# A change to a kernel

A Trainium2 kernel in raw Bass. Each change is traced through the code before it is run; then its result is given, and at the end why.

## The inputs

From the reference program:

~~~python
D_MODEL = 2048
BATCH = 1
SEQ = 512
DEPTH = 1
DEC_BATCH = 1
DEC_SEQ = 64
PAST_LEN = 256
CHUNK = 64
N_META = 16
EPS = 1e-6
MLSTM_H = 8
MLSTM_DH = 128
MLSTM_W = MLSTM_H * MLSTM_DH
HGRN_H = 4
HGRN_DK = 128
HGRN_DV = 128
HGRN_W = HGRN_H * HGRN_DV
RWKV_H = 8
RWKV_DH = 64
RWKV_W = RWKV_H * RWKV_DH
RWKV_RANK_W = 64
RWKV_RANK_A = 64
RWKV_GN_EPS = 64e-5
N_BRANCH = 3
A_SIZES = (MLSTM_W, MLSTM_W, MLSTM_W, MLSTM_H, MLSTM_H, MLSTM_W, MLSTM_W)
B_SIZES = (HGRN_H * HGRN_DK, HGRN_H * HGRN_DK, HGRN_W, HGRN_W)
C_SIZES = (RWKV_W, RWKV_W, RWKV_W, RWKV_RANK_W, RWKV_RANK_A, RWKV_W)
G_SIZES = (D_MODEL,) * N_BRANCH
A_COLS = sum(A_SIZES)
B_COLS = sum(B_SIZES)
C_COLS = sum(C_SIZES)
G_COLS = sum(G_SIZES)
N_IN = A_COLS + B_COLS + C_COLS + G_COLS
kernel_name = 'hybrid_mlstm_hgrn2_rwkv7_stream_step'
~~~

The reference program's inputs, by name, type and shape:

~~~text
x_prompt: float32 [1, 512, 2048]
x_sample: float32 [1, 64, 2048]
state_mlstm_C: float32 [1, 1, 8, 128, 128]
state_mlstm_n: float32 [1, 1, 8, 128]
state_mlstm_m: float32 [1, 1, 8]
state_hgrn_S: float32 [1, 1, 4, 128, 128]
state_rwkv_S: float32 [1, 1, 8, 64, 64]
cache_rwkv_shift: float32 [1, 1, 1, 2176]
meta_tokens: float32 [16, 2048]
norm_pre: float32 [1, 2048]
norm_post: float32 [1, 2048]
w_in: float32 [1, 2048, 15504]
mlstm_b_i: float32 [1, 8]
mlstm_b_f: float32 [1, 8]
mlstm_norm: float32 [1, 1024]
hgrn_lb_logits: float32 [1, 512]
hgrn_norm: float32 [1, 512]
rwkv_mu: float32 [1, 2176]
rwkv_w0: float32 [1, 512]
rwkv_w_up: float32 [1, 64, 512]
rwkv_a0: float32 [1, 512]
rwkv_a_up: float32 [1, 64, 512]
rwkv_k_k: float32 [1, 512]
rwkv_k_a: float32 [1, 512]
rwkv_r_k: float32 [1, 512]
rwkv_gn_g: float32 [1, 512]
rwkv_gn_b: float32 [1, 512]
w_proj_a: float32 [1, 1024, 2048]
w_proj_b: float32 [1, 512, 2048]
w_proj_c: float32 [1, 512, 2048]
w_out: float32 [1, 2048, 2048]
~~~

## The kernel

This version passes the check below. Parts that the changes do not touch are left out, as marked.

~~~python
from contextlib import ExitStack
import numpy as np
import concourse.bass as bass
from concourse import mybir
F32 = mybir.dt.float32
F32R = mybir.dt.float32r
ALU = mybir.AluOpType
ACT = mybir.ActivationFunctionType
AX = mybir.AxisListType
P = 128
D = 2048
KT = D // P
# ... lines 13 to 16 left out
FULL_COLS = ((0, 320, 0), (320, T, 576))
QUERY_COLS = ((0, 320, 0), (320, KEPT, 576))
EVEN_COLS = ((0, KEPT // 2, 0), (KEPT // 2, KEPT, 512))
OUT_COLS = [(0, 320), (320, KEPT)]
OUT_ROWS = [[(0, 128), (128, 256), (256, 320)], [(320, 448), (448, KEPT)]]
C0 = NS + NM
NCH = 5
# ... lines 24 to 30 left out
LEVELS = 7
# ... lines 32 to 45 left out
SHORT = NH_A * (A_TILES - A_RUN) - PLAIN
# ... lines 47 to 65 left out
PRODUCTS = 7
# ... lines 67 to 72 left out
    last = [n for n in range(PRODUCTS * p + m) if row_slot(n // PRODUCTS, n % PRODUCTS) == row_slot(p, m)]
# ... lines 74 to 82 left out
    return np.array([j for j in range(P) if not (j >> lv) & 1])
def seconds(lv):
    return np.array([j for j in range(P) if (j >> lv) & 1])
def constants():
# ... lines 87 to 90 left out
    masks = {
        "causal": np.concatenate([(s <= t) & live] + [s <= t] * 4, 1),
        "before": np.concatenate([(s < t) & live] + [s < t] * 4, 1),
        "levels": np.concatenate([np.tile(m[0:64, 0:64], (2, 1)) for m in [level_mask(lv) for lv in range(LEVELS - 1)] + [s == t]], 1),
# ... lines 95 to 98 left out
    at = {}
    for group in (full, masks):
        cols = 0
# ... lines 102 to 105 left out
(FULL, MASKS), CONST_AT = constants()
# ... lines 107 to 114 left out
        self.base, self.per, self.i, self.j = base, per, i, j
# ... lines 116 to 134 left out
class Steps:
# ... lines 136 to 138 left out
    def after(self, i, step):
        return self.sem, i * len(self.names) + (self.names.index(step) + 1)
    def done(self, instruction, step):
        assert self.names[self.next % len(self.names)] == step, step
        self.next += 1
        return instruction.then_inc(self.sem, 1)
STEPS = {
# ... lines 146 to 154 left out
    "mlstm_vector": """
        scalars head_m n0 v_rows v_weighted decay_args probs state1 state2 state3 state4 states inside
        num den_size stats den den_inv aggr den_inv2 h_var h_scale h_unit n_out y""",
    "mlstm_scalar": """
        k_rows decays state_out""",
    "mlstm_tensor": """
        k_turned v_turned m_everywhere scores updates inside carried h_turned states_turned""",
    "mlstm_pool": """
        masked h_mean h_rstd""",
# ... lines 164 to 180 stand in the diff
        unit_blocks""",
    "hgrn_vector": """
        logit logit0 soft_inv softmax bound rest f1 f2 f3 f k log_copy log_sums end_args args0 scaled0 args1
        ends khat meta_from_zero masked7 scaled1 args2 masked0 scaled2 args3 masked1 scaled3 args4 masked2
        scaled4 args5 masked3 scaled5 args6 masked4 scaled6 masked5 masked6 state1 state2 state3 state4
        states z1 z2 gate o_unit y""",
    "hgrn_scalar": """
        soft log_f decay_exp end_exp exp0 exp1 k_rows exp2 exp3 exp4 exp5 v_rows exp6 o_sum0 o_sum1
        o_sum2 o_sum3 o_sum4 o_log o_rstd""",
    "hgrn_tensor": """
        pairs7 pairs0 k_turned pairs1 pairs2 pairs3 v_turned pairs4 pairs5 pairs6 updates outputs
# ... lines 192 to 251 left out
def build(nc, x_all, w_stream, full_in, masks_in, vecs_in, low_in, c0_in, hgrn_s0, rwkv_s0, norm_post,
          y_prompt, y_sample, c_p, n_p, m_p, hs_p, rs_p, sh_p, c_s, n_s, m_s, hs_s, rs_s, sh_s):
    ctx = ExitStack()
    with ctx:
        def sb(name, cols, dt=F32, rows=P):
            return ctx.enter_context(nc.sbuf_tensor(name, [rows, cols], dt))
        def sem(name):
            return ctx.enter_context(nc.semaphore(name))
# ... lines 260 to 267 left out
        masks = sb("masks", MASKS.shape[1], mybir.dt.bfloat16)
# ... lines 269 to 289 left out
        acc = [ctx.enter_context(nc.psum_tensor(f"acc{k}", [P, 1024], F32)) for k in range(2)]
        br = [ctx.enter_context(nc.psum_tensor(f"branch{k}", [P, 1024], F32)) for k in range(2)]
        bra, brb = br
        ident = full[:, CONST_AT["ident"][0]:CONST_AT["ident"][1]]
# ... lines 294 to 313 left out
        def halves(bank, n=HALF):
# ... lines 315 to 319 left out
        def shift_in(act, f, n, dst, tile_done, evac_done):
            act.wait_ge(tile_done, n + 1)
            src = acc[SLOT_OF(n)]
            f(dst[:, 1:NS + 1], src[:, 0:NS], ACT.Copy)
            f(dst[:, NS + 2:C0 + 2], src[:, 832:848], ACT.Copy)
            return f(split2(dst[:, C0 + 2:T + 2]), prompt_part(src), ACT.Copy).then_inc(evac_done, 1)
# ... lines 326 to 336 left out
        cv = Carver()
# ... lines 338 to 350 left out
        cv = Carver()
# ... lines 352 to 360 left out
        cv = Carver(10 * T)
# ... lines 362 to 382 left out
        at = 6 * KH * TH
        cv = Carver(at)
        S1, S2 = cv(D // 2), cv(D // 2)
        u5_row, u3_row = cv(TH), cv(TH)
        cv = Carver(n_scr - 4 * 2 * TH)
        assert cv.at >= mlstm_end
        corner_tmp = [cv(2 * TH, 2, TH) for _ in range(4)]
        cv = Carver(at + D)
# ... lines 391 to 393 left out
        cv = Carver()
# ... lines 395 to 400 left out
        cv = Carver()
# ... lines 402 to 414 left out
        cv = Carver(x1)
        behind_k = cv(1280, 10, 128)
        AT = cv(1280, 10, 128)
        KTm = cv(1280, 10, 128)
        UU = cv(640, 10, 64)
        VV = cv(640, 10, 64)
        W1 = cv(640, 10, 64)
        assert cv.at <= x2
        TKT = behind_k[:, 0:5, :]
        TV = AT[:, 0:5, :].rearrange("p a b -> p (a b)").rearrange("p (q v) -> p q v", q=10)
        ysb = UU[:, :, :].rearrange("p a b -> p (a b)")[:, 0:T]
# ... lines 426 to 434 stand in the diff
        cv = Carver()
        bq, bk, bv, bz, bez, bef, bep, AL, qhat, khat, EE = (cv(T) for _ in range(11))
        QK = [cv(T), cv(T)]
        PS = cv(5 * 128, 5, 128)
        PT = [cv(5 * 128, 5, 128)]
        PSD = cv(5 * 64, 5, 64)
        khtok = cv(5 * 128, 5, 128)
        vbtok = cv(5 * 128, 5, 128)
        BST = cv(7 * 128, 7, 128)
        on = PT[0]
# ... lines 445 to 447 left out
        cv = Carver(n_scr - KT * KEPT)
        YIN = cv(KT * KEPT, KT, KEPT)
        ZF = YIN
        EARLY = (n_scr - hgrn_end) // KEPT
        place = [(k - EARLY) % KT for k in range(KT)]
        cv = Carver()
# ... lines 454 to 457 left out
        cv = Carver()
# ... lines 459 to 489 left out
        A_ = {k: steps(k) for k in ("mlstm_vector", "mlstm_scalar", "mlstm_tensor", "mlstm_pool")}
        C_ = {k: steps(k) for k in ("rwkv_vector", "rwkv_scalar", "rwkv_tensor", "rwkv_pool")}
        B_ = {k: steps(k) for k in ("hgrn_vector", "hgrn_scalar", "hgrn_tensor")}
        A2 = {k: steps(k) for k in ("norm_rows_tensor", "norm_rows_scalar")}
        R_ = {k: steps(f"row_{k}") for k in ("hi", "lo", "sums", "products", "copies", "adds", "sigmoids", "gates")}
        T_ = {k: steps(f"corner_{k}") for k in ("sums", "hi", "early_lo", "late_lo")}
        T1_ = {k: steps(f"first_corner_{k}") for k in ("sums", "hi", "lo")}
# ... lines 497 to 501 left out
        P_ = {k: steps(k) for k in ("merge_vector", "merge_scalar", "merge_tensor")}
# ... lines 503 to 505 left out
        block = ctx.enter_context(nc.Block())
        @block.sync
        def _(sp):
            sp.dma_start(vecs[:, :], vecs_in).then_inc(vecs_here, 16)
            for t in range(5):
                for a, b, src in given(t, ROWS[t]):
                    sp.dma_start(xt[a:b, t, :], src).then_inc(x_here[t], 16)
# ... lines 513 to 516 left out
            sp.dma_start(masks[:, :], masks_in).then_inc(masks_here, 16)
            def next_load(n, back=0):
# ... lines 519 to 521 left out
                if isinstance(nxt, int):
                    src = w_stream[stream_of(nxt) - back]
                else:
                    src = w_stream[bass.ds(sp.snap(nxt + (SHORT - back)), 1)].rearrange("a p n -> (a p) n")
                sp.dma_start(wraw[:, s, :], src).then_inc(w_here[s], 16)
# ... lines 527 to 541 left out
            for i in range(NH_A):
                for j in range(A_RUN):
                    n = A_AT + A_RUN * i + j + 1
                    if (i, j) == (1, 0):
                        sp.wait_ge(x_lo, KT)
                        for m, part in enumerate(corner(KLO, THI)):
                            sp.dma_start(xsave[m], part.bitcast(F32)).then_inc(corner_saved, 16)
# ... lines 549 to 555 left out
            def quarter(p, q):
                src = w_stream[pair_tiles(p)[q // 2]][:, D // 2 * (q % 2):D // 2 * (q % 2) + D // 2]
                sp.dma_start(q_raw[q], src).then_inc(q_here[q], 16)
# ... lines 559 to 632 left out
            def load_rows(a, b, s):
                sp.dma_start(YIN[:, place[a]:place[a] + b - a, :], yspill[a:b].rearrange("k p t -> p k t")).then_inc(y_here[s], 16)
# ... lines 635 to 691 left out
            def old_rows(t, h):
                a, b = ROW_TILES[t][3:5]
                for lo, hi, src in given_rows(a, b):
                    sp.dma_start(OLD_ROWS[t][lo:hi, half_cols(h)], src[:, half_cols(h)]).then_inc(res_here[t], 16)
# ... lines 696 to 731 left out
        def _(pe):
            mm = nc.tensor.matmul
            turn = nc.tensor.transpose
# ... lines 735 to 783 left out
            first_stages[4].append(lambda: pe.wait_ge(lo_done, 1))
# ... lines 785 to 787 left out
            def turn_setup():
                pt, vt, at = S0["setup_tensor"], S0["setup_vector"], S0["setup_scalar"]
# ... lines 790 to 793 left out
            def setup_ends():
                pt, vt = S0["setup_tensor"], S0["setup_vector"]
                pe.wait_ge(*vt.after(0, "ends"))
                pt.done(mm(brb[:, 0:56], ones8[:, :], ME[0:8, :, :].rearrange("p a b -> p (a b)"), start=True, stop=True), "ends_everywhere")
            pt, vt, at, gt = (A_[k] for k in ("mlstm_tensor", "mlstm_vector", "mlstm_scalar", "mlstm_pool"))
            def turn_kv(N, i, last=None):
# ... lines 800 to 802 left out
                pe.wait_ge(*vt.after(i, "head_m"))
# ... lines 804 to 811 left out
            def scores(i, q_tile):
                pe.wait_ge(*at.after(i, "k_rows"))
                pe.wait_ge(*vt.after(i, "head_m"))
                mm(bra[:, 0:SPLIT], ones8[:, :], DM[0:8, 0:SPLIT], start=True, stop=True)
                pt.done(mm(bra[:, 512:512 + T - SPLIT], ones8[:, :], DM[0:8, SPLIT:T], start=True, stop=True), "m_everywhere")
                pe.wait_ge(*vt.after(i, "v_rows"))
# ... lines 818 to 822 left out
            def values(i):
                pe.wait_ge(*vt.after(i, "decay_args"))
                pe.wait_ge(*vt.after(i, "v_weighted"))
# ... lines 826 to 832 left out
                pe.wait_ge(*vt.after(i, "probs"))
# ... lines 834 to 837 left out
            def carried(i):
                pe.wait_ge(*vt.after(i, "states"))
# ... lines 840 to 843 left out
            def turn_h(i):
                pe.wait_ge(*vt.after(i, "h_unit"))
# ... lines 846 to 869 left out
            def turn_n():
                pe.wait_ge(*vt.after(NH_A - 1, "y"))
# ... lines 872 to 880 left out
            def row_product(p, name, operand, x):
                m = STEPS["row_products"].split().index(name)
                slot, bank = row_slot(p, m), row_banks[(PRODUCTS * p + m) % 6]
# ... lines 884 to 891 left out
            for p in range(N_PAIRS):
# ... lines 893 to 895 left out
                if p:
                    pe.wait_ge(*added(p - 1, "u2"))
# ... lines 898 to 900 left out
                else:
                    pe.wait_ge(evac_done, G_AT + PLAIN)
                    pe.wait_ge(*T_["early_lo"].after(KH // 2 - 1, "t2"))
# ... lines 904 to 906 left out
                else:
                    pe.wait_ge(*T_["late_lo"].after(KH // 2 - 1, "t4"))
                row_product(p, "p4", "a22", T4)
                if p:
                    pe.wait_ge(*added(p - 1, "u3"))
                else:
                    pe.wait_ge(*T1_["lo"].after(KH // 2 - 1, "t1"))
# ... lines 914 to 920 left out
            pt, vt, at, gt = (C_[k] for k in ("rwkv_tensor", "rwkv_vector", "rwkv_scalar", "rwkv_pool"))
            with looped(pe, 0, NP_C) as i:
                def N(j):
                    return Num(C_N, C_TILES, i, j)
                def ranks():
# ... lines 926 to 933 left out
                def lengths():
                    pe.wait_ge(*at.after(i, "kk_squares"))
# ... lines 936 to 938 left out
                def bonus():
                    pe.wait_ge(*vt.after(i, "bonus_terms"))
# ... lines 941 to 944 left out
                halves64 = [slice(0, 64), slice(64, 128)]
# ... lines 946 to 948 left out
                def turn_to_rows(src, bank, step, ready):
                    pe.wait_ge(*vt.after(i, ready))
                    for c in range(NCH):
                        last = turn(bank[:, P * c:P * c + P], src[:, span(c)], ident)
                    pt.done(last, step)
                def pairs(lhs, rhs, step, free):
                    if step == "bu_":
                        pe.wait_ge(*vt.after(i, "kE"))
                    for f in free:
                        pe.wait_ge(*f)
                    for c in range(NCH):
# ... lines 960 to 1003 stand in the diff
                    for q in range(10):
                        c, h = q % 5, q // 5
                        for r in halves64:
# ... lines 1007 to 1013 stand in the diff
                    for c in range(NCH):
                        for h, r in enumerate(halves64):
                            last = mm(brb[r, P * c:P * c + P], kkT[:, c, r], DDT[:, 5 * h + c, :], start=True, stop=True)
# ... lines 1017 to 1023 stand in the diff
                        last = mm(bra[0:n, 512 * h:512 * h + 64], TKT[r, c, 0:n], RST[r, c, :], start=True, stop=True)
                    pt.done(last, f"u_carried{c}")
                def to_state(c):
                    ut = utok.rearrange("p a b -> p (a b)")
                    heads = [slice(0, 64), slice(64, 128)]
                    def end_state():
# ... lines 1030 to 1048 left out
                    pe.wait_ge(*vt.after(i, f"u{c}"))
# ... lines 1050 to 1056 left out
                def means():
                    pe.wait_ge(*vt.after(i, "state5"))
                    pe.wait_ge(*at.after(i, "out4"))
# ... lines 1060 to 1067 left out
                def turn_states():
                    pe.wait_ge(*vt.after(i, "y_centred"))
# ... lines 1070 to 1078 left out
                def turned_again(ready, src, bank, step, when):
                    pe.wait_ge(*at.after(i, ready))
                    turn_to_rows(src, bank, step, when)
                plan = [
                    (1, lambda: turn_to_rows(cvv, brb, "v_turned", "bonus")),
                    (2, lambda: turned_again("kk_rows", bE, bra, "bE_turned", "bE")),
                    (3, lambda: turned_again("v_rows", kE, brb, "kE_turned", "kE")),
                ]
                block, free = 1, (at.after(i, "bE_rows"), at.after(i, "kE_rows"))
                for name, lhs, rhs in (("bu", bh, kkh), ("uk", kh, kkh), ("yb", bh, rh), ("yk", kh, rh)):
# ... lines 1089 to 1104 stand in the diff
                    block += 2
                plan += [(block + 1, means), (block + 2, turn_states), (block + 5, variances)]
                assert block + 5 <= 4 * KT
                products([N(4), N(5), N(6), N(7)], plan)
            pt, vt, at = (B_[k] for k in ("hgrn_tensor", "hgrn_vector", "hgrn_scalar"))
            with looped(pe, 0, NH_B) as i:
                def N(j):
                    return Num(B_N, B_TILES, i, j)
                def turn_rows(src, bank, step):
                    for c in range(NCH):
# ... lines 1115 to 1123 left out
                def level_pairs(lv):
                    pe.wait_ge(*vt.after(i, f"scaled{lv}" if lv else f"masked{LEVELS}"))
# ... lines 1126 to 1133 left out
                def same_token():
                    pe.wait_ge(*vt.after(i, "k"))
# ... lines 1136 to 1138 left out
                def updates():
                    pe.wait_ge(*at.after(i, "v_rows"))
# ... lines 1141 to 1145 left out
                def outputs():
                    pe.wait_ge(*vt.after(i, "states"))
# ... lines 1148 to 1153 left out
                def turn_o():
                    pe.wait_ge(*vt.after(i, "o_unit"))
# ... lines 1156 to 1160 left out
                def turn_k():
                    pe.wait_ge(*vt.after(i, "khat"))
# ... lines 1163 to 1169 left out
                products([N(2), N(3), N(4), N(5)],
# ... lines 1171 to 1175 left out
                         cols=[FULL_COLS, EVEN_COLS, EVEN_COLS, EVEN_COLS], used=x_used)
            pe.wait_ge(*E_["shift_vector"].after(0, "columns"))
            E_["shift_tensor"].done(turn(brb[0:64, 0:P], shpad[:, :], ident), "shift_turned")
            pt, vt, at = P_["merge_tensor"], P_["merge_vector"], P_["merge_scalar"]
            banks3 = [acc[0], acc[1], bra]
            RANGES = [range(0, 8), range(8, 12), range(12, 16)]
            with looped(pe, 0, KT // 2) as i:
                for j in range(2):
# ... lines 1184 to 1186 left out
                    for b in range(3):
                        if j:
                            pe.wait_ge(*vt.after(i, f"part{b}_0"))
                        elif b == 2:
                            pe.wait_ge(*vt.after(i, "part0_0"))
# ... lines 1192 to 1208 left out
                pe.wait_ge(*vt.after(i, "part1_1"))
# ... lines 1210 to 1218 left out
            cols = [((a, b, 0),) for a, b in OUT_COLS]
            top = KT // 2 - 1
            product(OUT_N, {k: [lambda k=k: pe.wait_ge(z_split, k + 1)] for k in range(KT)}, unevacuated=KT, cols=cols[0])
# ... lines 1222 to 1232 left out
        def _(act):
# ... lines 1234 to 1243 left out
            def plain(n, dst):
                f(split2(dst[:, 0:KEPT]), source(n), ACT.Copy).then_inc(evac_done, 1)
# ... lines 1246 to 1250 left out
            def in_order(n, dst, scale=1.0, meta=True):
                act.wait_ge(tile_done, n + 1)
                placed(dst, acc[SLOT_OF(n)], ACT.Copy, meta=meta, scale=scale).then_inc(evac_done, 1)
# ... lines 1254 to 1275 left out
            placed(XF[0:8, :], acc[0], ACT.Copy, rows=slice(32, 40)).then_inc(evac_done, 1)
# ... lines 1277 to 1298 left out
            G, V, S, Q = (A_[k] for k in ("mlstm_tensor", "mlstm_vector", "mlstm_scalar", "mlstm_pool"))
# ... lines 1300 to 1345 left out
            def first_corner_hi(c):
                act.wait_ge(*T1_["sums"].after(c, "t1"))
                T1_["hi"].done(f(xh[:, 2 * c:2 * c + 2, THI], first_tmp[c % 2], ACT.Copy), "t1")
            def row_hi(p, name):
                m = STEPS["row_hi"].split().index(name)
                if name[0] == "a":
                    q = {"a11": 0, "a12": 1, "a22": 3}[name]
                    act.wait_ge(q_here[q], 16 * p + 16)
                    src = q_raw[q]
                else:
                    act.wait_ge(*R_["sums"].after(p, name))
                    src = {"s1": S1, "s2": S2, "s3": S3, "s4": S2}[name][:, :]
# ... lines 1358 to 1364 left out
            def first_row(p):
                act.wait_ge(*R_["products"].after(p, "p1"))
                if p:
                    act.wait_ge(*R_["adds"].after(p - 1, "u2"))
# ... lines 1369 to 1426 left out
            G, V, S, Q = (C_[k] for k in ("rwkv_tensor", "rwkv_vector", "rwkv_scalar", "rwkv_pool"))
            act.wait_ge(states_out, 16 * (2 * NH_A + 2))
            with looped(act, 0, NP_C) as i:
# ... lines 1430 to 1437 left out
                act.wait_ge(*G.after(i, "ranks"))
# ... lines 1439 to 1456 left out
                act.wait_ge(*S.after(i, "kk_log"))
# ... lines 1458 to 1462 left out
                def rows_of(dst, bank, after, step):
                    act.wait_ge(*G.after(i, after))
                    S.done(f(dst[:, :, :].rearrange("p a b -> p (a b)"), bank[:, 0:5 * P], ACT.Copy), step)
                rows_of(kkT, bra, "kk_turned", "kk_rows")
                rows_of(vT, brb, "v_turned", "v_rows")
                rows_of(bET, bra, "bE_turned", "bE_rows")
                rows_of(kET, brb, "kE_turned", "kE_rows")
                act.wait_ge(*V.after(i, "z"))
# ... lines 1471 to 1492 stand in the diff
                    act.wait_ge(*G.after(i, f"y_part{c}"))
                    for h in range(2):
                        r = slice(64 * h, 64 * h + 64)
                        last = f(ysb[r, START[c]:START[c] + LEN[c]], brb[r, 640 * h:640 * h + LEN[c]], ACT.Copy)
                    S.done(last, f"out{c}")
                    if c == 1:
                        act.wait_ge(gates_out[0], i * 32 + 16 * (ROW_STORES + 1))
# ... lines 1500 to 1512 left out
            G, V, S = (B_[k] for k in ("hgrn_tensor", "hgrn_vector", "hgrn_scalar"))
            def branch_hi(k):
# ... lines 1515 to 1519 left out
                f(xh[:, k, 0:KEPT], YIN[:, place[k], :], ACT.Copy).then_inc(y_hi, 1)
            def head(i, last_head=False):
# ... lines 1522 to 1554 left out
                src = source(N(3))
                f(split2(bz[:, 0:KEPT]), src, ACT.Copy)
                f(split2(bez[:, 0:KEPT]), src, ACT.Exp, scale=-1.0).then_inc(evac_done, 1)
# ... lines 1558 to 1583 left out
            G, V, S = P_["merge_tensor"], P_["merge_vector"], P_["merge_scalar"]
# ... lines 1585 to 1613 left out
            def square_rows(p, i, j):
                act.wait_ge(*OUT_[p]["tensor"].after(i, f"turned{j}"))
                tile = act.snap(i * 2 + j) if not isinstance(i, int) else i * 2 + j
                for m, (a, b) in enumerate(OUT_ROWS[p]):
                    part = squares[0:b - a, 3 * p + m, bass.ds(tile, 1)]
# ... lines 1619 to 1637 left out
        def _(dve):
# ... lines 1639 to 1721 left out
            G, V, S, Q = (A_[k] for k in ("mlstm_tensor", "mlstm_vector", "mlstm_scalar", "mlstm_pool"))
            dve.wait_ge(*S0["setup_pool"].after(0, "mlstm_cleared"))
            split_lo(A_AT + 2)
            def head(N, i, stores=None):
                def own(step):
                    dve.wait_ge(*V.after(i, step))
# ... lines 1728 to 1732 left out
                dve.wait_ge(*G.after(i, "v_turned"))
                v.tensor_copy(vtok[0:C0, 0, 0:P], brb[0:C0, 0:P])
                V.done(v.tensor_copy(vtok[:, 1:5, 0:P], brb[:, P:5 * P].rearrange("p (c n) -> p c n", c=4)), "v_rows")
# ... lines 1736 to 1747 left out
                dve.wait_ge(*Q.after(i, "masked"))
# ... lines 1749 to 1754 left out
                V.done(v.tensor_copy(AST[:, 1, :], bra[:, 129:258]), "state1")
# ... lines 1756 to 1792 left out
                dve.wait_ge(*Q.after(i, "h_rstd"))
# ... lines 1794 to 1815 left out
            def corners(c):
                k, kk = slice(2 * c, 2 * c + 2), slice(KH + 2 * c, KH + 2 * c + 2)
                t3, t2, t4 = (corner_tmp[(3 * c + m) % 4] for m in range(3))
                (h11, l11), (h12, l12), (h21, l21), (h22, l22) = ([a.bitcast(F32) for a in corner(*kt)] for kt in ((k, TLO), (k, THI), (kk, TLO), (kk, THI)))
                S = T_["sums"]
                def own(step):
                    dve.wait_ge(*S.after(c, step))
# ... lines 1823 to 1831 left out
                if c:
                    dve.wait_ge(*T_["early_lo"].after(c - 1, "t2"))
# ... lines 1834 to 1841 left out
            def last_corner_lo(c):
                k = slice(2 * c, 2 * c + 2)
                dve.wait_ge(*T_["hi"].after(c, "t4"))
                add(T4[1][:, k, :], corner_tmp[(3 * c + 2) % 4], T4[0][:, k, :].bitcast(F32), ALU.subtract, T_["late_lo"], "t4")
            def first_corner(c):
                k, tmp = slice(2 * c, 2 * c + 2), first_tmp[c % 2]
                (h11, l11), (h12, l12) = ([a.bitcast(F32) for a in corner(k, t)] for t in (TLO, THI))
                if c >= 2:
                    dve.wait_ge(*T1_["lo"].after(c - 2, "t1"))
# ... lines 1851 to 1855 left out
            def first_corner_lo(c):
                k = slice(2 * c, 2 * c + 2)
                dve.wait_ge(*T1_["hi"].after(c, "t1"))
# ... lines 1859 to 1871 left out
            def row_lo(p, name):
                slot = row_slot(p, STEPS["row_lo"].split().index(name))
                src = {"a11": q_raw[0], "a12": q_raw[1], "a22": q_raw[3], "s1": S1, "s2": S2, "s3": S3[:, :], "s4": S2}[name]
# ... lines 1875 to 1905 left out
            dve.wait_ge(*T_["late_lo"].after(KH // 2 - 1, "t4"))
# ... lines 1907 to 1913 left out
            for p in range(N_PAIRS):
# ... lines 1915 to 1939 left out
                dve.wait_ge(*R_["adds"].after(p, "u2"))
# ... lines 1941 to 1953 left out
                dve.wait_ge(*R_["adds"].after(p, "u3"))
# ... lines 1955 to 1965 left out
            G, V, S, Q = (C_[k] for k in ("rwkv_tensor", "rwkv_vector", "rwkv_scalar", "rwkv_pool"))
            with looped(dve, 0, NP_C) as i:
                def N(j):
                    return Num(C_N, C_TILES, i, j)
                def own(step):
                    dve.wait_ge(*V.after(i, step))
                def tt(out, a, b, op, step=None):
                    ins = v.tensor_tensor(out, a, b, op)
                    return V.done(ins, step) if step else ins
# ... lines 1975 to 1985 left out
                dve.wait_ge(*S.after(i, "rank_exps"))
# ... lines 1987 to 2015 left out
                dve.wait_ge(*S.after(i, "decay_exps"))
                dve.wait_ge(*S.after(i, "kk_squares"))
# ... lines 2018 to 2024 left out
                dve.wait_ge(*G.after(i, "kk_lengths"))
# ... lines 2026 to 2030 left out
                dve.wait_ge(*S.after(i, "kk_rsqrt"))
# ... lines 2032 to 2042 left out
                tt(kE, kE, ck, ALU.mult, "kE")
                dve.wait_ge(*G.after(i, "bonus_sums"))
                own("v")
                V.done(v.tensor_copy(RST[:, 0, :], brb[:, 896:960]), "state0")
                V.done(v.tensor_tensor(split2(bon), halves(brb), split2(cvv), ALU.mult), "bonus")
                dve.wait_ge(evac_done, N(3) + 1)
                own("kk")
                mixed(cz, PB[1], DD, pv[:, MU + 3:MU + 4], V, i, "z")
                halves64 = [slice(0, 64), slice(64, 128)]
                def masked(dst, h, name, bank, after, step):
# ... lines 2053 to 2077 stand in the diff
                dve.wait_ge(*G.after(i, "kE_turned"))
                masked(AT, 0, "before", bra, "bu_", "bu0")
                masked(AT, 1, "before", brb, "bu_", "bu1")
                masked(KTm, 0, "before", bra, "uk_", "uk0")
                masked(KTm, 1, "before", brb, "uk_", "uk1")
                split_lo(N(5))
                masked(BM, 0, "causal", bra, "yb_", "yb0")
# ... lines 2085 to 2095 stand in the diff
                V.done(v.tensor_scalar(ybuf[:, :], ybuf[:, :], 1.0, None, ALU.add), "z1")
                own("z1")
                for lv in range(1, LEVELS):
                    dve.wait_ge(*G.after(i, f"au{lv}"))
                    lower_parts(lv)
                    if lv == 1:
                        split_lo(N(6))
                    dve.wait_ge(*G.after(i, f"du{lv}"))
# ... lines 2104 to 2111 left out
                dve.wait_ge(*G.after(i, "solved"))
                V.done(v.tensor_copy(TV[:, :, :].rearrange("p q n -> p (q n)"), bra[:, 0:640]), "tv")
# ... lines 2114 to 2127 left out
                        V.done(v.tensor_copy(RST[:, 1, :], bra[:, 256:320]), "state1")
# ... lines 2129 to 2148 left out
            dve.wait_ge(*C_["rwkv_scalar"].after(NP_C - 1, "z_exp"))
# ... lines 2150 to 2152 left out
            G, V, S = (B_[k] for k in ("hgrn_tensor", "hgrn_vector", "hgrn_scalar"))
            def branch_lo(k):
                dve.wait_ge(y_hi, k + 1)
                v.tensor_tensor(xl[:, k, 0:KEPT], YIN[:, place[k], :], xh[:, k, 0:KEPT].bitcast(F32), ALU.subtract).then_inc(y_split, 1)
            def head(i, last_head=False):
                def N(j):
                    return Num(B_N, B_TILES, i, j)
                def own(step):
                    dve.wait_ge(*V.after(i, step))
# ... lines 2162 to 2231 left out
                def level_masked(lv):
# ... lines 2233 to 2236 left out
                    bank = brb[:, o:o + 5 * 64].rearrange("p (c n) -> p c n", c=5)
                    V.done(v.copy_predicated(PSD[:, :, :], chosen(lv).bitcast(mybir.dt.uint16).to_broadcast([P, NCH, 64]), bank), f"masked{lv}")
                def level_last():
                    dve.wait_ge(*G.after(i, f"pairs{LEVELS - 1}"))
# ... lines 2241 to 2244 left out
                def same_token():
                    dve.wait_ge(*G.after(i, f"pairs{LEVELS}"))
# ... lines 2247 to 2280 left out
                V.done(v.tensor_copy(BST[:, 1, :], bra[:, P:2 * P]), "state1")
# ... lines 2282 to 2287 left out
                V.done(v.tensor_scalar(ez, ez, 1.0, None, ALU.add), "z1")
# ... lines 2289 to 2291 left out
                V.done(v.scalar_tensor_tensor(out=gz, in0=gz, scalar=lbv[:, 5:6], in1=ez, op0=ALU.mult, op1=ALU.mult), "gate")
# ... lines 2293 to 2311 left out
            G, V, S = P_["merge_tensor"], P_["merge_vector"], P_["merge_scalar"]
            dve.wait_ge(y_split, KT)
            banks3 = [acc[0], acc[1], bra]
            def merged(i, j, n, between=None):
# ... lines 2316 to 2318 left out
                for b in range(3):
                    if between:
                        between(b)
                    if b < 2:
                        dve.wait_ge(*G.after(i, f"proj{b}_{j}"))
                    else:
                        dve.wait_ge(tile_done, n + 1)
                    dst = mz[b]
# ... lines 2327 to 2354 left out
            def rows_out(p, i, j):
                col = dve.snap(i * 256 + 128 * j) if not isinstance(i, int) else 256 * i + 128 * j
                dve.wait_ge(*OUT_[p]["scalar"].after(i, f"squares{j}"))
                part = gain[:, bass.ds(col, P)]
# ... lines 2359 to 2401 left out
        def _(pool):
# ... lines 2403 to 2431 left out
            G, V, Sc, Q = (A_[k] for k in ("mlstm_tensor", "mlstm_vector", "mlstm_scalar", "mlstm_pool"))
            pool.wait_ge(consts_here, 16)
            pool.wait_ge(masks_here, 16)
            with looped(pool, 0, NH_A) as i:
                m = mask("causal")
                pool.wait_ge(*Sc.after(i, "decays"))
                g.tensor_tensor(WW[0:C0, 0, 0:C0], WW[0:C0, 0, 0:C0], m[0:C0, 0:C0], ALU.mult)
                Q.done(g.tensor_tensor(WW[:, 1:5, :], WW[:, 1:5, :], m[:, P:2 * P].unsqueeze(1).to_broadcast([P, 4, P]), ALU.mult), "masked")
                pool.wait_ge(*V.after(i, "h_var"))
                Q.done(g.tensor_tensor(smA[:, 4, :], smA[:, 3, :], eps[:, :].to_broadcast([P, NCH]), ALU.add), "h_mean")
                pool.wait_ge(*Q.after(i, "h_mean"))
                Q.done(g.tensor_tensor(smA[:, 5, :], smA[:, 4, :], minus_half[:, :].to_broadcast([P, NCH]), ALU.pow), "h_rstd")
# ... lines 2444 to 2451 stand in the diff
                pool.wait_ge(out_means[p], 1)
                g.tensor_tensor(small[:, 40 + a:40 + b], small[:, 32 + a:32 + b], minus_half[:, :].to_broadcast([P, b - a]), ALU.pow).then_inc(out_rstd[p], 1)
            pool.wait_ge(out_sums[0], 2)
            row_scales(0, (0, 3))
            pool.wait_ge(out_sums[1], 1)
            row_scales(1, (3, 5))
_OUTS = [
# ... lines 2459 to 2464 left out
def _columns():
    aq, ak, av, ao, az = 0, 1024, 2048, 3088, 4112
    b, c, g = 5136, 7184, 9360
    at, gate = [None, c + 1536], 0
# ... lines 2469 to 2484 left out
def kernel(**inputs):
# ... lines 2486 to 2493 left out
    tiles = [_tile(gates, 0) if c is None else _tile(w_in, c) for c in _columns()]
    tiles += [_tile(w_proj, P * j) for j in range(KT)] + [_tile(a["w_out"][0], P * j) for j in range(KT)]
    def cols(x):
# ... lines 2497 to 2507 left out
    ranks = np.concatenate([a["rwkv_w_up"][0], a["rwkv_a_up"][0]], 0)
# ... lines 2509 to 2532 left out
~~~

## The check

Each version is built for the chip and then run in the instruction-level simulator with its race detector on. The run must end, and the outputs must be finite and agree with the reference within bounds. A version can fail by a data race, a semaphore race, a deadlock, NaN or inf, wrong values, a read of memory that it has not written, or a refusal by the build. The simulator fills memory that was never written with NaN and refuses most reads of bytes that still belong to an earlier tile.

## Change 1, to the kernel above

~~~diff
--- before.py
+++ after.py
@@ -164,17 +164,16 @@
     "rwkv_vector": """
         vectors negated streams_apart ranks1 a log_decay log_sums log_decay_sums k_step k kk_raw
         k_factor k_new r_step r bonus_terms end_decays rh kk_floor v_step v kk b kkh bh kh bE kE state0
-        bonus z_step z bu0 bu1 uk0 uk1 yb0 yb1 yk0 yk1 low0 inv0 w1 z1 low1 inv1 low2 inv2 z2 low3 inv3
-        gate low4 inv4 low5 inv5 low6 inv6 tv u0 state1 u1 state2 u2 state3 u3 state4 u4 state5
+        bonus z_step z bu0 bu1 uk0 uk1 yb0 yb1 yk0 yk1 low0 inv0_part inv0 w1 z1 low1 inv1 low2 inv2 z2 low3 inv3
+        gate low4 inv4 low5 inv5_part inv5 low6 inv6 tv u0 state1 u1 state2 u2 state3 u3 state4 u4 state5
         y_centred y_unit y_affine y_bonus y""",
     "rwkv_scalar": """
-        rank_exps decay_exps kk_squares kk_log kk_rsqrt kk_rows v_rows bE_rows kE_rows z_exp t0_0 t0_1
-        t1_0 t1_1 t2_0 t2_1 t3_0 t3_1 t4_0 t4_1 t5_0 t5_1 t6_0 t6_1 tk out0 out1 out2 out3 out4
+        rank_exps decay_exps kk_squares kk_log kk_rsqrt kk_rows v_rows bE_rows kE_rows z_exp t0
+        t1 t2 t3 t4 t5 tk out0 out1 out2 out3 out4
         y_squares y_log y_rstd state_out""",
     "rwkv_tensor": """
-        ranks kk_lengths bonus_sums kk_turned v_turned bE_turned kE_turned bu_ uk_ yb_ yk_ uk_v turned0_0 turned0_1 au1 du1 au2 turned1_0 turned1_1 du2 au3 turned2_0 turned2_1
-        du3 au4 turned3_0 turned3_1 du4 au5 turned4_0 turned4_1 du5 au6 turned5_0 turned5_1 du6
-        turned6_0 turned6_1 solved u_carried0 y_part0 state_part0 u_carried1 state_part1 y_part1
+        ranks kk_lengths bonus_sums kk_turned v_turned bE_turned kE_turned bu_ uk_ yb_ yk_ uk_v turned0 au1 du1 turned1 au2 du2 turned2 au3
+        du3 turned3 au4 du4 turned4 au5 du5 turned5 au6 du6 solved u_carried0 y_part0 state_part0 u_carried1 state_part1 y_part1
         u_carried2 state_part2 y_part2 u_carried3 state_part3 y_part3 u_carried4 state_part4 y_part4
         y_sums states_turned y_square_sums""",
     "rwkv_pool": """
@@ -426,9 +425,12 @@
         utok = VV[:, 0:2, :]
         r_out = VV[:, 2:4, :].rearrange("p a b -> p (a b)")
         cv = Carver(x2)
-        DD1 = cv(1280, 10, 128)
+        DD1 = cv(704, 11, 64)
+        EE0 = cv(704, 11, 64)
+        DDP = EE0[:, 0:10, :].rearrange("p q n -> p (q n)").rearrange("p (j n) -> p j n", j=5)
         DDT = cv(1280, 10, 128)
         assert cv.at <= x3
+        SLOTS = [(brb, P * k) for k in range(8)] + [(bra, 768), (bra, 896)]
         cv = Carver(x2)
         yc, ysq, yv = cv(T), cv(T), cv(T)
         pv = pk[:, 0:PAIR_VECS + 4]
@@ -960,44 +962,60 @@
                         for r, bank in zip(halves64, br):
                             last = mm(bank[:, P * c:P * c + P], lhs[r, span(c)], rhs[r, span(c)], start=True, stop=True)
                     pt.done(last, step)
-                def join(lhs, rhs, step):
-                    for q in range(10):
-                        for m, r in enumerate(halves64):
-                            last = mm(bra[r, 512 * m + 32 * q:512 * m + 32 * q + 32], lhs[r, q, r], rhs(q, r), start=True, stop=True)
-                    pt.done(last, step)
+                UNITS = ([(2 * j + m, m) for j in range(5) for m in range(2)]
+                         + [(2 * j + m, 1 - m) for j in range(5) for m in range(2)])
+                def place(q, m, crossed):
+                    half, n = (q % 2, q // 2 * 2 + m) if crossed else (m, q)
+                    return halves64[half], n
+                def a_d(lv, crossed):
+                    for q, m in UNITS:
+                        r, (to, n) = halves64[m], place(q, m, crossed)
+                        first = DD1[r, q, :].rearrange("p (b two w) -> p b two w", two=2, w=1 << lv)[:, :, 0, :]
+                        last = mm(bra[to, 32 * n:32 * n + 32], AT[r, q, r], first, start=True, stop=True)
+                    pt.done(last, f"au{lv}")
+                def d_a_d(lv, crossed):
+                    for q, m in UNITS:
+                        r, (at_, n) = halves64[m], place(q, m, crossed)
+                        d = DDP[at_, q // 2, r] if crossed else EE0[r, q, :]
+                        last = mm(bra[r, 32 * q:32 * q + 32], d, UU[at_, n, 0:32], start=True, stop=True)
+                    pt.done(last, f"du{lv}")
                 def level_a_d(lv):
-                    pe.wait_ge(*vt.after(i, f"inv{lv - 1}"))
                     if lv == 1:
-                        pe.wait_ge(*vt.after(i, "w1"))
-                        pe.wait_ge(*at.after(i, "t0_1"))
+                        pe.wait_ge(*at.after(i, "t0"))
+                    else:
+                        pe.wait_ge(*vt.after(i, f"inv{lv - 1}"))
+                        if lv < LEVELS - 1:
+                            turn_pairs(lv - 1)
+                        else:
+                            turn_squares(DD1, lv - 1)
                     pe.sem_inc(joins_begun, 1)
                     if lv < LEVELS - 1:
-                        join(AT, lambda q, r: DD1[r, q, r].rearrange("p (b two w) -> p b two w", two=2, w=1 << lv)[:, :, 0, :], f"au{lv}")
+                        a_d(lv, lv > 1)
                     else:
                         for j, (h, c) in enumerate(late):
-                            last = mm(bra[64:128, 64 * j:64 * j + 64], AT[0:64, 5 * h + c, 64:128], DD1[0:64, 5 * h + c, 0:64], start=True, stop=True)
+                            last = mm(bra[64:128, 64 * j:64 * j + 64], AT[0:64, 5 * h + c, 64:128], DD1[0:64, 5 * h + c, :], start=True, stop=True)
                         pt.done(last, f"au{lv}")
                 def level_d_a_d(lv):
                     pe.wait_ge(*vt.after(i, f"low{lv}"))
-                    if lv > 1:
-                        pe.wait_ge(*at.after(i, f"t{lv - 1}_1"))
                     pe.sem_inc(joins_begun, 1)
                     if lv < LEVELS - 1:
-                        join(DDT, lambda q, r: UU[r, q, 0:32], f"du{lv}")
+                        d_a_d(lv, lv > 1)
                     else:
                         for j, (h, c) in enumerate(late):
-                            last = mm(bra[64:128, 512 + 64 * j:576 + 64 * j], DDT[64:128, 5 * h + c, 64:128], UU[64:128, j, :], start=True, stop=True)
+                            last = mm(bra[0:64, 64 * j:64 * j + 64], UU[64:128, j, :], DDT[64:128, 5 * h + c, 64:128], start=True, stop=True)
                         pt.done(last, f"du{lv}")
-                def turn_level(lv, h):
-                    if h:
-                        pe.wait_ge(*at.after(i, f"t{lv}_0"))
-                    elif lv > 1:
-                        pe.wait_ge(*at.after(i, f"t{lv - 1}_1"))
-                    pe.wait_ge(*vt.after(i, f"inv{lv}"))
-                    src = DD1 if lv else DDT
-                    for c in range(NCH):
-                        last = turn(brb[:, P * c:P * c + P], src[:, 5 * h + c, :], ident)
-                    pt.done(last, f"turned{lv}_{h}")
+                def turn_pairs(lv):
+                    for j in range(5):
+                        last = turn(brb[:, P * j:P * j + P], DD1[:, 2 * j:2 * j + 2, :].rearrange("p q n -> p (q n)"), ident)
+                    pt.done(last, f"turned{lv}")
+                def turn_squares(src, lv):
+                    for k, (bank, o) in enumerate(SLOTS):
+                        w = (k - 1) % 10
+                        last = turn(bank[:, o:o + P], src[:, w:w + 2, :].rearrange("p q n -> p (q n)"), ident)
+                    pt.done(last, f"turned{lv}")
+                def turn_first():
+                    pe.wait_ge(*vt.after(i, "w1"))
+                    turn_squares(EE0, 0)
                 def w1():
                     pe.wait_ge(*vt.after(i, "yk0"))
                     pe.wait_ge(*at.after(i, "v_rows"))
@@ -1007,7 +1025,7 @@
                             last = mm(bra[r, 64 * q:64 * q + 64], KTm[:, q, r], vT[:, c, 64 * h:64 * h + 64], start=True, stop=True)
                     pt.done(last, "uk_v")
                 def solved():
-                    pe.wait_ge(*at.after(i, "t6_1"))
+                    pe.wait_ge(*vt.after(i, "inv6"))
                     for q in range(10):
                         for r in halves64:
                             mm(bra[r, 64 * q:64 * q + 64], DDT[:, q, r], W1[:, q, :], start=True, stop=True)
@@ -1017,7 +1035,8 @@
                     pt.done(last, "solved")
                 def from_state(c):
                     pe.wait_ge(*vt.after(i, "tv" if c == 0 else f"state{c}"))
-                    pe.wait_ge(*at.after(i, "tk"))
+                    if c == 0:
+                        pe.wait_ge(*at.after(i, "tk"))
                     n = LEN[c]
                     for h in range(2):
                         r = slice(64 * h, 64 * h + 64)
@@ -1089,16 +1108,13 @@
                     block += 3
                     plan.append((block, lambda name=name, lhs=lhs, rhs=rhs, free=free: pairs(lhs, rhs, f"{name}_", free)))
                     free = (vt.after(i, name + "1"),)
-                plan += [(block + 3, w1), (block + 5, lambda: turn_level(0, 0)), (block + 6, lambda: turn_level(0, 1))]
-                block += 1
-                block += 7
+                plan += [(block + 3, w1), (block + 5, turn_first)]
+                block += 8
                 for lv in range(1, LEVELS):
                     plan.append((block, lambda lv=lv: level_a_d(lv)))
-                    if lv > 1:
-                        plan += [(block, lambda lv=lv: turn_level(lv - 1, 0)), (block + 1, lambda lv=lv: turn_level(lv - 1, 1))]
-                    plan.append((block + 2, lambda lv=lv: level_d_a_d(lv)))
+                    plan.append((block + (2 if lv < LEVELS - 1 else 3), lambda lv=lv: level_d_a_d(lv)))
                     block += 4
-                plan += [(block, lambda: turn_level(6, 0)), (block + 1, lambda: turn_level(6, 1)), (block + 3, solved)]
+                plan += [(block + 1, solved)]
                 block += 4
                 for c in range(NCH):
                     plan += [(block, lambda c=c: from_state(c)), (block + 1, lambda c=c: to_state(c))]
@@ -1471,22 +1487,30 @@
                 last_rows(3, PB[1])
                 act.wait_ge(y_out, i * 16 + 16 * NH_A)
                 S.done(f(ybuf[:, :], cz, ACT.Exp, scale=-1.0), "z_exp")
-                def other_side(lv):
-                    dst = DDT if lv else DD1
-                    for h in range(2):
-                        act.wait_ge(*G.after(i, f"turned{lv}_{h}"))
-                        S.done(f(dst[:, 5 * h:5 * h + 5, :].rearrange("p a b -> p (a b)"), brb[:, 0:5 * P], ACT.Copy), f"t{lv}_{h}")
-                other_side(0)
+                def squares_out(dst, lv):
+                    for m, to, k in ((1, 0, 0), (1, 8, 8), (0, 0, 1), (0, 7, 8), (0, 9, 0)):
+                        bank, o = SLOTS[k]
+                        n = 2 if k == 8 else 8 if m else 7 if k else 1
+                        r = slice(64 * m, 64 * m + 64)
+                        src = bank[r, o:o + P * n].rearrange("p (q two s) -> p q two s", q=n, two=2)[:, :, m, :]
+                        last = f(dst(r, slice(to, to + n)), src, ACT.Copy)
+                    S.done(last, f"t{lv}")
+                def pairs_out(lv):
+                    act.wait_ge(*G.after(i, f"turned{lv}"))
+                    S.done(f(DDP[:, :, :].rearrange("p a b -> p (a b)"), brb[:, 0:5 * P], ACT.Copy), f"t{lv}")
+                act.wait_ge(*G.after(i, "turned0"))
+                squares_out(lambda r, qs: DD1[r, qs, :], 0)
                 act.wait_ge(gates_out[0], i * 32 + 16 * (ROW_STORES))
                 plain(N(4), gbuf[0][:, :])
                 split_hi(N(6))
                 for lv in range(1, 4):
-                    other_side(lv)
+                    pairs_out(lv)
                 act.wait_ge(gates_out[1], i * 32 + 16 * (ROW_STORES))
                 plain(N(5), gbuf[1][:, :])
                 split_hi(N(7))
-                for lv in range(4, LEVELS):
-                    other_side(lv)
+                pairs_out(4)
+                act.wait_ge(*G.after(i, "turned5"))
+                squares_out(lambda r, qs: DDT[r, qs, r], 5)
                 act.wait_ge(*G.after(i, "solved"))
                 S.done(f(TKT[:, :, :].rearrange("p a b -> p (a b)"), brb[:, 0:5 * P], ACT.Copy), "tk")
                 for c in range(NCH):
@@ -2053,25 +2077,28 @@
                     m = masks[:, CONST_AT[name][0]:CONST_AT[name][0] + 5 * P]
                     dve.wait_ge(*G.after(i, after))
                     tt(dst[:, 5 * h:5 * h + 5, :].rearrange("p a b -> p (a b)"), bank[:, 0:5 * P], m, ALU.mult, step)
-                def part(m, r):
-                    return bra[r, 512 * m:512 * m + 320].rearrange("p (q n) -> p q n", q=10)
+                parts_of = bra[:, 0:320].rearrange("p (q n) -> p q n", q=10)
                 def lower_parts(lv):
                     at = CONST_AT["down"][0] + 32 * lv
+                    if lv > 1:
+                        dve.wait_ge(*S.after(i, f"t{lv - 1}"))
                     if lv < LEVELS - 1:
-                        for m, r in enumerate(halves64):
-                            last = tt(UU[r, :, 0:32], part(m, r), masks[r, at:at + 32].unsqueeze(1).to_broadcast([64, 10, 32]), ALU.mult)
+                        last = tt(UU[:, :, 0:32], parts_of, masks[:, at:at + 32].unsqueeze(1).to_broadcast([P, 10, 32]), ALU.mult)
                     else:
                         last = v.tensor_copy(UU[64:128, 0:8, :].rearrange("p a b -> p (a b)"), bra[64:128, 0:512])
                     V.done(last, f"low{lv}")
                 def subtract_parts(lv):
                     if lv < LEVELS - 1:
-                        for m, r in enumerate(halves64):
-                            cols = DD1[r, :, r].rearrange("p q (b two w) -> p q b two w", two=2, w=1 << lv)[:, :, :, 0, :]
-                            last = tt(cols, cols, part(m, r).rearrange("p q (b w) -> p q b w", w=1 << lv), ALU.subtract)
+                        cols = DD1[:, 0:10, :].rearrange("p q (b two w) -> p q b two w", two=2, w=1 << lv)[:, :, :, 0, :]
+                        last = tt(cols, cols, parts_of.rearrange("p q (b w) -> p q b w", w=1 << lv), ALU.subtract)
+                        if lv == LEVELS - 2:
+                            V.done(last, "inv5_part")
+                            own("inv5_part")
+                            last = v.tensor_copy(DD1[64:128, 10, :], DD1[64:128, 0, :])
                     else:
                         for h in range(2):
-                            cols = DD1[64:128, 5 * h + 1:5 * h + 5, 0:64]
-                            last = tt(cols, cols, bra[64:128, 512 + 256 * h:768 + 256 * h].rearrange("p (q n) -> p q n", q=4), ALU.subtract)
+                            last = v.tensor_scalar(DDT[0:64, 5 * h + 1:5 * h + 5, 64:128], bra[0:64, 256 * h:256 * h + 256].rearrange("p (q n) -> p q n", q=4),
+                                                   -1.0, None, ALU.mult)
                     V.done(last, f"inv{lv}")
                 own("kE")
                 own("z")
@@ -2085,11 +2112,16 @@
                 masked(BM, 1, "causal", brb, "yb_", "yb1")
                 masked(KM, 0, "causal", bra, "yk_", "yk0")
                 masked(KM, 1, "causal", brb, "yk_", "yk1")
-                up = masks[:, CONST_AT["up"][0]:CONST_AT["up"][1]]
-                tt(UU[:, :, :], AT[:, :, 1::2], up.unsqueeze(1).to_broadcast([P, 10, 64]), ALU.mult, "low0")
+                up = CONST_AT["up"][0]
+                for m, r in enumerate(halves64):
+                    last = tt(UU[r, :, 0:32], AT[r, :, 64 * m + 1:64 * m + 64:2],
+                              masks[r, up + 32 * m:up + 32 * m + 32].unsqueeze(1).to_broadcast([64, 10, 32]), ALU.mult)
+                V.done(last, "low0")
                 dve.wait_ge(*Q.after(i, "unit_blocks"))
                 own("low0")
-                tt(DDT[:, :, 1::2], DDT[:, :, 1::2], UU[:, :, :], ALU.subtract, "inv0")
+                tt(EE0[:, 0:10, 1::2], EE0[:, 0:10, 1::2], UU[:, :, 0:32], ALU.subtract, "inv0_part")
+                own("inv0_part")
+                V.done(v.tensor_copy(EE0[64:128, 10, :], EE0[64:128, 0, :]), "inv0")
                 dve.wait_ge(*G.after(i, "uk_v"))
                 V.done(v.tensor_copy(W1[:, :, :].rearrange("p q n -> p (q n)"), bra[:, 0:640]), "w1")
                 dve.wait_ge(*S.after(i, "z_exp"))
@@ -2444,8 +2476,10 @@
             G, V, Sc, Q = (C_[k] for k in ("rwkv_tensor", "rwkv_vector", "rwkv_scalar", "rwkv_pool"))
             with looped(pool, 0, NP_C) as i:
                 pool.wait_ge(*G.after(i, "yk_"))
-                each = ident.unsqueeze(1).to_broadcast([P, 10, P])
-                Q.done(g.tensor_tensor(DDT[:, :, :], each, each, ALU.mult), "unit_blocks")
+                unit = CONST_AT["levels"][0] + 64 * (LEVELS - 1)
+                each = masks[:, unit:unit + 64].unsqueeze(1).to_broadcast([P, 10, 64])
+                g.tensor_tensor(EE0[:, 0:10, :], each, each, ALU.mult)
+                Q.done(g.memset(DDT[:, :, :], 0.0), "unit_blocks")
             def row_scales(p, cols):
                 a, b = cols
                 g.tensor_scalar(small[:, 32 + a:32 + b], small[:, 24 + a:24 + b], 1.0 / D, EPS, ALU.mult, ALU.add).then_inc(out_means[p], 1)
~~~

### Trace

1. Hunks in order.
   - STEPS: vector gains `inv0_part` and `inv5_part`. Scalar goes from `t0_0`…`t6_1` to `t0`…`t5`. Tensor goes to `turned0`…`turned5`.
   - Carving: DD1 is 11x64 and EE0 is 11x64, DDP is a view of EE0, DDT keeps 10x128, and SLOTS names ten 128-column places in brb and bra.
   - PE: `join` becomes `a_d` and `d_a_d`; turns become `turn_pairs`, `turn_squares` and `turn_first`; `solved` waits `inv6`; `tk` is waited only at c=0; the plan is renumbered.
   - ACT: `squares_out` and `pairs_out`.
   - DVE: `parts_of`, `lower_parts`, `subtract_parts`, `low0`, and `inv0` into EE0.
   - Pool: identity into EE0, zero into DDT.

2. Step order against the `done` assertions.
   - PE issues `uk_v`, turned0, au1, du1, turned1, au2, …, du5, turned5, au6, du6, solved. The list reads the same.
   - ACT issues z_exp, t0, t1 to t3, t4, t5, tk. It matches.
   - DVE issues low0, inv0_part, inv0, w1, z1, and later low5, inv5_part, inv5, low6, inv6, tv. It matches.

3. Plan numbers. Four pair groups of 3 take block from 1 to 13, then +8 gives 21, as before (1+7). Levels start at 21, 25, 29, 33, 37, 41. The last d_a_d is at 44, `solved` at 46, and the block ends at 49 as before.
   - ACT's `plain(N(4))` follows t0, which needs turned0 (block 18), ahead of tile N(6) at block 32.
   - `plain(N(5))` follows t3, which needs turned3 (block 33), ahead of block 48. No cycle shows.
   - low5 now waits t4 on ACT behind `split_hi(N(7))`; the old du5 waited `t4_1` at the same block. The new wait sits on DVE, whose printed `split_lo(N(6))` is at lv 1, before any such wait. The N(7) split is not printed.

4. `squares_out`: does each square reach its place? SLOTS[k] holds the turn of src[:, w:w+2] with w=(k-1)%10.
   - For m=1 the square is w+1: k=0..7 gives 10,1,…,7 into 0..7, and square 10's lower half is a copy of square 0. k=8,9 gives 8,9.
   - For m=0 the square is w: k=1..7 gives 0..6, k=8,9 gives 7,8, k=0 gives 9.
   - All twenty halves land once, with transposed rows and the right half column. This closes by the numbers.

5. Who writes EE0[0:64,10,:] and DD1[0:64,10,:] before k=0 turns them? Only rows 64:128 are copied. The product of rows 0:64 lands in columns 0:64 of the upper output rows, which `two=2 … [:, :, m, :]` never takes.
   - Could a NaN there spread through the turn into used columns? The bytes lie in the shared scratch carved again and again (`Carver()`, corner arrays, `at = 6 * KH * TH`, and later yc, ysq, yv from x2). Earlier phases write that scratch, so the leftovers are likely finite. The exact cover at x2+640 and x2+1344 in the first trip depends on unprinted offsets. Open only as a modest risk.

6. Algebra of the crossed levels. `turn_pairs` gives DDP[64*(q%2)+s, q//2, p] = DD1[p, q, s].
   - For q=3, m=0: a_d writes bra[64:128] at n=2, so UU[64:128,2]. d_a_d uses DDP[64:128, 1, 0:64] with the same UU and writes bra[0:64, 96:128], which is square q=3, m=0.
   - `subtract_parts` then reads parts_of at q=3 for partitions 0:64. Consistent.
   - The uncrossed level 1 uses EE0[r,q,:] with n=q. Consistent.
   - The "down" mask is now applied by q%2 rather than m. Old code already used 32 columns local to each half, and levels below 6 repeat every 64 rows, so the halves agree.

7. Last level: lhsT=UU[64:128,j], rhs=DDT[64:128,q,64:128] gives the transpose of the old product, negated by `tensor_scalar` into DDT[0:64,q,64:128]. The remaining off-diagonal blocks come from `g.memset(DDT…, 0.0)`. The c=0 blocks stay zero, as `late` covers c=1..4.

8. Ordering of brb and bra.
   - turned0 waits w1, after DVE's last reads of brb (yk1) and bra. au1 waits t0.
   - turned2 follows inv2, behind low2, which waits t1; turned5 follows inv5, behind t4; `solved` follows inv6, behind low6, which waits t5.
   - During t5 ACT reads brb and bra columns 768 up (second bank) while au6 writes bra 0:512 (first bank). Different banks.
   - du1 reads EE0 before turned1; ACT's t1 overwrites it only after turned1. PE reads DDP after low{lv}, which follows t{lv-1}.

9. Row tiles. Both halves now write one bank, where the old code used 512*m.
   - In d_a_d crossed, unit (9,1) runs row half 1 into output half 1, then (0,1) runs row half 0 into output half 1. The Trainium skill's PSUM page warns that two TensorE writes from different row tiles into one bank and quadrant collide if simultaneous.
   - These are matmuls of one queue, completing in program order as the TensorE page states, with disjoint columns and single-shot `start=True`. A chip hazard remains; a detector of unordered accesses has queue order between them.

10. Pool. `tensor_tensor` into EE0 carries no increment; the memset behind it does. Each core takes the instructions in order, so the memset finishing on all cores implies the first is done; the GPSIMD page's stale-read warning concerns partitions of another core, and neither instruction reads the other's output.
   - Identity sits at levels offset 384, the seventh 64-column mask, and `masks_here` was waited.
   - EE0 is now written after `yk_` instead of after turned0. Prior readers of yc and ysq end before `yk_` of the next trip through the masked chain.
   - Could `cz`, read by z_exp, lie there? Its carving is not printed.

11. Space and names. The region grows from 2560 to 2688 columns against `assert cv.at <= x3`; x3 is not printed, so nothing follows. `place` becomes local to the PE function; no printed PE line indexes the list. `from_state` drops repeats of a `tk` wait already met at c=0.

12. Weighing. No certain fault follows from the printed lines. The riskiest new access is ACT's write of DDP over EE0, closed by turned1 following du1 on PE. Leftovers in block 10, the same-bank row tiles and the unprinted x3 stay as doubts. The forecast is a pass.

Verdict before the run: it passes the check (chance of passing: 70 in 100).

### Result

The version failed with a data race.

~~~text
PsumBankConflict: PSUM bank conflict (core 0): PE WRITE(branch0) and the earlier PE WRITE(branch0) both use PSUM bank 4, partitions 0-31, and nothing orders them: the earlier instruction is PE instruction #7030 and engine PE is only synchronized with PE instructions through #7004. PSUM collision: two Tensor Engine matmuls from different row tiles (stationary operands at SBUF partitions 0 and 64, tiling mode 64x64) write the same PSUM bank quadrant (partitions 0-63 and 0-63) without ordering. The PE array runs different row tiles of one tiling mode concurrently; on trn2 this is NRT error 1004 (PSUM_COLLISION) at 4 or more fp32 columns per matmul and silently wrong sums at 1-2 columns.
Prior Instruction I-7185 :  PE Matmult out=[dt.float32@branch0_set+256:[[1024, 64], [1, 32]]] in=[dt.float32@scratch_set+8805:[[17168, 64], [8, 8], [1, 4]], dt.float32@scratch_set+4672:[[17168, 64], [1, 64]]] start_tensor_calc=True stop_tensor_calc=True tile_size=(64, 64) tile_position=(0, 0) 
Current Instruction I-7187 :  PE Matmult out=[dt.float32@branch0_set+32:[[1024, 64], [1, 32]]] in=[dt.float32@scratch_set+1107045:[[17168, 64], [8, 8], [1, 4]], dt.float32@scratch_set+1102464:[[17168, 64], [1, 64]]] start_tensor_calc=True stop_tensor_calc=True tile_size=(64, 64) tile_position=(64, 0) 
~~~

## Trying a fix

Step 9 found this, but relied on queue order. In crossed `a_d`, I-7185 is unit (8,0), n=8, +256, from row 0; I-7187 is unit (0,1), n=1, +32, from row 64. Both write bank 4, partitions 0-63. Crossed `d_a_d` has the same slip; both need a completion wait between tens.

~~~diff
--- before.py
+++ after.py
@@ -173,6 +173,7 @@
         y_squares y_log y_rstd state_out""",
     "rwkv_tensor": """
-        ranks kk_lengths bonus_sums kk_turned v_turned bE_turned kE_turned bu_ uk_ yb_ yk_ uk_v turned0 au1 du1 turned1 au2 du2 turned2 au3
-        du3 turned3 au4 du4 turned4 au5 du5 turned5 au6 du6 solved u_carried0 y_part0 state_part0 u_carried1 state_part1 y_part1
+        ranks kk_lengths bonus_sums kk_turned v_turned bE_turned kE_turned bu_ uk_ yb_ yk_ uk_v turned0 au1 du1 turned1
+        au2_part au2 du2_part du2 turned2 au3_part au3 du3_part du3 turned3 au4_part au4 du4_part du4 turned4
+        au5_part au5 du5_part du5 turned5 au6 du6 solved u_carried0 y_part0 state_part0 u_carried1 state_part1 y_part1
         u_carried2 state_part2 y_part2 u_carried3 state_part3 y_part3 u_carried4 state_part4 y_part4
         y_sums states_turned y_square_sums""",
@@ -968,15 +969,21 @@
                     half, n = (q % 2, q // 2 * 2 + m) if crossed else (m, q)
                     return halves64[half], n
+                def first_ten_done(k, crossed, last, step):
+                    if crossed and k == 9:
+                        pt.done(last, step)
+                        pe.wait_ge(*pt.after(i, step))
                 def a_d(lv, crossed):
-                    for q, m in UNITS:
+                    for k, (q, m) in enumerate(UNITS):
                         r, (to, n) = halves64[m], place(q, m, crossed)
                         first = DD1[r, q, :].rearrange("p (b two w) -> p b two w", two=2, w=1 << lv)[:, :, 0, :]
                         last = mm(bra[to, 32 * n:32 * n + 32], AT[r, q, r], first, start=True, stop=True)
+                        first_ten_done(k, crossed, last, f"au{lv}_part")
                     pt.done(last, f"au{lv}")
                 def d_a_d(lv, crossed):
-                    for q, m in UNITS:
+                    for k, (q, m) in enumerate(UNITS):
                         r, (at_, n) = halves64[m], place(q, m, crossed)
                         d = DDP[at_, q // 2, r] if crossed else EE0[r, q, :]
                         last = mm(bra[r, 32 * q:32 * q + 32], d, UU[at_, n, 0:32], start=True, stop=True)
+                        first_ten_done(k, crossed, last, f"du{lv}_part")
                     pt.done(last, f"du{lv}")
                 def level_a_d(lv):
~~~

Within either ten, each output half has one row tile; the wait separates the tens at levels 2 to 5. PE waits only for its own issued matmul, so no cycle forms. Eight new names follow issue order and restore the tensor step count that the kernel had before the change. One merged vector operation still reads each result. Hidden risks remain in leftovers of block 10, the last level and later trips, which makes a pass likely but not certain. Chance of passing: 80 in 100.

The patched version passed the check.

The run bears out the completion wait between the tens: the check reports no conflict. The patched version was not run on a chip. The patch cures the fault, and the waits at `k == 9` in `a_d` and `d_a_d` keep the merged layout. They give up the overlap of the two tens at levels 2 to 5. No run tested the `d_a_d` wait alone, so its need rests on the code.

## Why change 1 failed

The deciding rule is in the message and in the Trainium skill's PSUM page: different row tiles may not access one bank × quadrant at the same time, and software must order them.

Before the change, `join` wrote `bra[r, 512 * m + 32 * q:...]`, so each row tile had its own bank and its own output half. The merged columns take away the first. The crossed levels take away the second.

A chip would be harmed too: with 32 columns per matmul, the page and the message give error 1004.

The trace in hindsight. Step 9 found the hazard and closed it wrongly: "a detector of unordered accesses has queue order between them". It assumed that one queue and in-order completion separate row tiles. The TensorE page it leaned on shows matmuls of different row tiles starting about 4 ns apart and running concurrently. Disjoint columns and `start=True` are no defence, since the collision is per bank × quadrant.

Step 9 named only a `d_a_d` pair, which was correctly computed. The reported pair is in `a_d`, which `place` would have shown: `q % 2` chooses the output half while m chooses the row tile. Step 9 saw that `512*m` goes and did not ask what it protected. Step 12 then ranked the point as a doubt. Its sentence "No certain fault follows from the printed lines" is false: the printed `UNITS`, `place` and `a_d` hold the fault.

The square placement of step 4 recounts correctly. The leftovers of step 5 stand unchanged in the patched version, which passed.

To carry over. When the outputs of matmuls on different row tiles are re-aimed, list (row tile, bank, output partitions) for all matmuls that have no completion wait between them, not only for neighbours: the reported pair has another matmul between its two. Two row tiles of one tiling mode in one bank × quadrant need ordering beyond the PE queue, even with disjoint columns.
